# A change to a kernel

A Trainium2 kernel in raw Bass for eight cores. Each change is traced through the code before it is run; then its result is given, and at the end why.

## The reference

~~~python
import math
import jax, jax.numpy as jnp
from jax import lax
import numpy as np
D_MODEL = 1024
BATCH = 8
SEQ = 4096
DEPTH = 4
HEAD_DIM = 64
ATTN_WIDTH = 3 * D_MODEL // 4
ATTN_HEADS = ATTN_WIDTH // HEAD_DIM
DILATED_GROUPS = ((128, 1), (512, 4), (2048, 16))
HEADS_PER_GROUP = ATTN_HEADS // len(DILATED_GROUPS)
ATTN_BLOCK = 128
ROT_DIM = HEAD_DIM // 4
ROPE_THETA = 500000.0
CONV_WIDTH = D_MODEL // 2
CONV_K = 3
SG_WIDTH = D_MODEL // 2
SG_CHUNK = 128
SG_GROUPS = 4
SG_GROUP_CH = SG_WIDTH // SG_GROUPS
N_BRANCH = 3
D_FF = 4 * D_MODEL
PLE_DIM = 256
RMS_EPS = 1e-6
LN_EPS = 1e-5
IN_WIDTH = 3 * ATTN_WIDTH + 3 * CONV_WIDTH + 2 * SG_WIDTH + N_BRANCH * D_MODEL
kernel_name = 'hybrid_gated_dilated_conv_sgu_trunk'
def rms_norm(x, g):
    xf = x.astype(jnp.float32)
    y = xf * lax.rsqrt(jnp.mean(xf * xf, axis=-1, keepdims=True) + RMS_EPS)
    return (y * g.astype(jnp.float32)).astype(x.dtype)
def layer_norm(x, g, b):
    xf = x.astype(jnp.float32)
    mu = jnp.mean(xf, axis=-1, keepdims=True)
    xc = xf - mu
    y = xc * lax.rsqrt(jnp.mean(xc * xc, axis=-1, keepdims=True) + LN_EPS)
    return (y * g.astype(jnp.float32) + b.astype(jnp.float32)).astype(x.dtype)
def rotary_partial(t, cos, sin):
    half = ROT_DIM // 2
    x1 = t[..., :half]
    x2 = t[..., half:ROT_DIM]
    rot = jnp.concatenate([x1 * cos - x2 * sin, x2 * cos + x1 * sin], axis=-1)
    return jnp.concatenate([rot, t[..., ROT_DIM:]], axis=-1)
def dilated_causal_attention(q, k, v, window, dilation):
    bsz, S, H, E = q.shape
    span = window // dilation
    assert span <= ATTN_BLOCK
    unit = dilation * ATTN_BLOCK
    L = -(-S // unit) * unit
    M = L // dilation
    NB = M // ATTN_BLOCK
    def to_blocks(t):
        t = jnp.pad(t, ((0, 0), (0, L - S), (0, 0), (0, 0)))
        t = t.reshape(bsz, M, dilation, H, E).transpose(0, 2, 3, 1, 4)
        return t.reshape(bsz, dilation, H, NB, ATTN_BLOCK, E)
    def with_prev(t):
        prev = jnp.pad(t, ((0, 0), (0, 0), (0, 0), (1, 0), (0, 0), (0, 0)))[:, :, :, :-1]
        return jnp.concatenate([prev, t], axis=-2)
    qb = to_blocks(q)
    kw = with_prev(to_blocks(k))
    vw = with_prev(to_blocks(v))
    s = jnp.einsum('brhnqe,brhnke->brhnqk', qb, kw).astype(jnp.float32) * (HEAD_DIM ** -0.5)
    qi = jnp.arange(ATTN_BLOCK)[:, None]
    kj = jnp.arange(2 * ATTN_BLOCK)[None, :]
    dist = qi + ATTN_BLOCK - kj
    band = (dist >= 0) & (dist <= span)
    blk = jnp.arange(NB)[:, None, None]
    mask = band[None] & (blk * ATTN_BLOCK + kj[None] - ATTN_BLOCK >= 0)
    s = jnp.where(mask, s, -jnp.inf)
    lse = jax.nn.logsumexp(s, axis=-1)
    probs = jnp.exp(s - lse[..., None])
    o = jnp.einsum('brhnqk,brhnke->brhnqe', probs.astype(v.dtype), vw)
    o = o.reshape(bsz, dilation, H, M, E).transpose(0, 3, 1, 2, 4).reshape(bsz, L, H, E)[:, :S]
    lse = lse.reshape(bsz, dilation, H, M).transpose(0, 3, 1, 2).reshape(bsz, L, H)[:, :S]
    return o, lse
def dilated_mixture(q, k, v):
    outs, lses = [], []
    for g, (window, dilation) in enumerate(DILATED_GROUPS):
        sl = slice(g * HEADS_PER_GROUP, (g + 1) * HEADS_PER_GROUP)
        o, l = dilated_causal_attention(q[:, :, sl], k[:, :, sl], v[:, :, sl], window, dilation)
        outs.append(o)
        lses.append(l)
    alpha = jax.nn.softmax(jnp.stack(lses, axis=0), axis=0)
    ya = jnp.concatenate([o * alpha[g][..., None].astype(o.dtype) for g, o in enumerate(outs)], axis=2)
    bsz, S = q.shape[0], q.shape[1]
    return ya.reshape(bsz, S, ATTN_WIDTH)
def short_conv(z, w):
    C = z.shape[-1]
    return lax.conv_general_dilated(z, w[:, None, :].astype(z.dtype), window_strides=(1,),
                                    padding=[(CONV_K - 1, 0)],
                                    dimension_numbers=('NWC', 'WIO', 'NWC'),
                                    feature_group_count=C)
def spatial_gating(zs, ln_g, ln_b, w_s, b_s):
    bsz, S, _ = zs.shape
    zs = jax.nn.gelu(zs, approximate=False)
    u, v = zs[..., :SG_WIDTH], zs[..., SG_WIDTH:]
    v = layer_norm(v, ln_g, ln_b)
    v = v.reshape(bsz, S // SG_CHUNK, SG_CHUNK, SG_GROUPS, SG_GROUP_CH)
    causal = jnp.tril(jnp.ones((SG_CHUNK, SG_CHUNK), dtype=bool))
    w = jnp.where(causal[None], w_s, jnp.zeros_like(w_s))
    sv = jnp.einsum('gts,bnsgc->bntgc', w, v) + b_s.T[None, None, :, :, None]
    return u * sv.reshape(bsz, S, SG_WIDTH)
def setup_inputs(seed: int = 0) -> dict:
    key = jax.random.key(seed)
    ks = jax.random.split(key, 24)
    def nrm(k, shape, scale):
        return jax.random.normal(k, shape, dtype=jnp.float32) * scale
    def gain(k, shape):
        return 1.0 + 0.05 * jax.random.normal(k, shape, dtype=jnp.float32)
    x = nrm(ks[0], (BATCH, SEQ, D_MODEL), 1.0)
    p = nrm(ks[1], (DEPTH, BATCH, SEQ, PLE_DIM), 1.0)
    offsets = jax.random.randint(ks[2], (BATCH, 1), 0, 1024, dtype=jnp.int32)
    positions = offsets + jnp.arange(SEQ, dtype=jnp.int32)[None, :]
    return {
        'x': x,
        'p': p,
        'positions': positions,
        'norm_mix_g': gain(ks[3], (DEPTH, D_MODEL)),
        'w_in': nrm(ks[4], (DEPTH, D_MODEL, IN_WIDTH), D_MODEL ** -0.5),
        'conv_w': nrm(ks[5], (DEPTH, CONV_K, CONV_WIDTH), CONV_K ** -0.5),
        'sg_ln_g': gain(ks[6], (DEPTH, SG_WIDTH)),
        'sg_ln_b': nrm(ks[7], (DEPTH, SG_WIDTH), 0.02),
        'sg_w': nrm(ks[8], (DEPTH, SG_GROUPS, SG_CHUNK, SG_CHUNK), SG_CHUNK ** -0.5),
        'sg_b': gain(ks[9], (DEPTH, SG_GROUPS, SG_CHUNK)),
        'w_branch_a': nrm(ks[10], (DEPTH, ATTN_WIDTH, D_MODEL), ATTN_WIDTH ** -0.5),
        'w_branch_b': nrm(ks[11], (DEPTH, CONV_WIDTH, D_MODEL), CONV_WIDTH ** -0.5),
        'w_branch_c': nrm(ks[12], (DEPTH, SG_WIDTH, D_MODEL), SG_WIDTH ** -0.5),
        'w_out': nrm(ks[13], (DEPTH, D_MODEL, D_MODEL), 0.5 * D_MODEL ** -0.5),
        'norm_mlp_g': gain(ks[14], (DEPTH, D_MODEL)),
        'w_up': nrm(ks[15], (DEPTH, D_MODEL, D_FF), D_MODEL ** -0.5),
        'w_down': nrm(ks[16], (DEPTH, D_FF, D_MODEL), 0.5 * D_FF ** -0.5),
        'norm_ple_g': gain(ks[17], (DEPTH, D_MODEL)),
        'w_ple_gate': nrm(ks[18], (DEPTH, D_MODEL, D_MODEL), D_MODEL ** -0.5),
        'w_ple_proj': nrm(ks[19], (DEPTH, PLE_DIM, D_MODEL), 0.5 * PLE_DIM ** -0.5),
        'norm_final_g': gain(ks[20], (D_MODEL,)),
    }
def reference(x, p, positions, norm_mix_g, w_in, conv_w, sg_ln_g, sg_ln_b, sg_w, sg_b,
              w_branch_a, w_branch_b, w_branch_c, w_out, norm_mlp_g, w_up, w_down,
              norm_ple_g, w_ple_gate, w_ple_proj, norm_final_g):
    bsz, S, _ = x.shape
    inv_freq = ROPE_THETA ** (-(jnp.arange(0, ROT_DIM, 2, dtype=jnp.float32) / ROT_DIM))
    ang = positions.astype(jnp.float32)[..., None] * inv_freq
    cos = jnp.cos(ang)[:, :, None, :].astype(x.dtype)
    sin = jnp.sin(ang)[:, :, None, :].astype(x.dtype)
    widths = [ATTN_WIDTH, ATTN_WIDTH, ATTN_WIDTH, CONV_WIDTH, CONV_WIDTH, CONV_WIDTH, 2 * SG_WIDTH]
    splits = [int(c) for c in np.cumsum(widths)]
    h = x
    for i in range(DEPTH):
        a = rms_norm(h, norm_mix_g[i])
        z = a @ w_in[i]
        zq, zk, zv, zx, zb, zc, zs, zg = jnp.split(z, splits, axis=-1)
        q = rotary_partial(zq.reshape(bsz, S, ATTN_HEADS, HEAD_DIM), cos, sin)
        k = rotary_partial(zk.reshape(bsz, S, ATTN_HEADS, HEAD_DIM), cos, sin)
        v = zv.reshape(bsz, S, ATTN_HEADS, HEAD_DIM)
        ya = dilated_mixture(q, k, v)
        yb = zb * short_conv(zc * zx, conv_w[i])
        yc = spatial_gating(zs, sg_ln_g[i], sg_ln_b[i], sg_w[i], sg_b[i])
        gates = jax.nn.sigmoid(zg.reshape(bsz, S, N_BRANCH, D_MODEL))
        m = (gates[:, :, 0] * (ya @ w_branch_a[i])
             + gates[:, :, 1] * (yb @ w_branch_b[i])
             + gates[:, :, 2] * (yc @ w_branch_c[i]))
        h = h + m @ w_out[i]
        c = rms_norm(h, norm_mlp_g[i])
        h = h + jnp.square(jax.nn.relu(c @ w_up[i])) @ w_down[i]
        e = rms_norm(h, norm_ple_g[i])
        h = h + jax.nn.sigmoid(e @ w_ple_gate[i]) * (p[i] @ w_ple_proj[i])
    return rms_norm(h, norm_final_g)
~~~

## The kernel

This version passes the check below. Parts that the changes do not touch are left out, as marked.

~~~python
import math
from contextlib import ExitStack
import numpy as np
import concourse.bass as bass
import concourse.mybir as mybir
from concourse.bass_utils import run_bass_kernel_spmd
F32 = mybir.dt.float32
BF16 = mybir.dt.bfloat16
I32 = mybir.dt.int32
AF = mybir.ActivationFunctionType
ALU = mybir.AluOpType
S = 4096
D = 1024
T = 512
NT = S // T
NB = S // 128
KC = D // 128
NL = 4
INW = 7936
DFF = 4096
PLE = 256
DILS = (1, 4, 16)
RMS_EPS = 1e-6
LN_EPS = 1e-5
C_Q, C_K, C_V = 0, 768, 1536
C_X, C_B, C_C = 2304, 2816, 3328
C_SU, C_SV = 3840, 4352
C_G = 4864
ENGS = ("pe", "act", "dve", "pool", "sp")
NSP = 100
NPL = 40
class Res:
    __slots__ = ("writers", "readers", "bw", "br", "part", "excl")
    def __init__(self):
        self.writers = {}
        self.readers = {}
        self.bw = {}
        self.br = {}
        self.part = False
        self.excl = False
def merge(dst, src):
    for k, v in src.items():
        if dst.get(k, 0) < v:
            dst[k] = v
class Prog:
    def __init__(self, nc):
        self.nc = nc
        self.streams = {e: [] for e in ENGS}
        self.count = {e: 0 for e in ENGS}
        self.seen = {e: {} for e in ENGS}
        self.semh = {}
        self.res = {}
        self.rr = {"sp": 0, "pool": 0}
        for i in range(NSP):
            self.count["d%d" % i] = 0
        for i in range(NPL):
            self.count["p%d" % i] = 0
    def R(self, *key):
        r = self.res.get(key)
        if r is None:
            r = self.res[key] = Res()
        return r
    def _deps(self, eng, reads, writes, parts, extra=None):
# ... lines 64 to 91 left out
        st = self.streams[eng]
# ... lines 93 to 107 left out
    def op(self, eng, fn, reads=(), writes=(), parts=()):
        self._deps(eng, reads, writes, parts)
        self.count[eng] += 1
        v = self.count[eng]
        self.streams[eng].append(("o", fn, eng, 1))
        self._mark(eng, v, reads, writes, parts)
    def dma(self, out, in_, reads=(), writes=(), parts=(), q="sp", tr=False):
        n = NSP if q == "sp" else NPL
        i = self.rr[q]
        self.rr[q] = (i + 1) % n
        sem = ("d%d" if q == "sp" else "p%d") % i
        self._deps(q, reads, writes, parts, {sem: self.count[sem]})
        self.count[sem] += 16
        v = self.count[sem]
        if tr:
            self.streams[q].append(("o", lambda e, o=out, i_=in_: e.dma_start_transpose(out=o, in_=i_), sem, 16))
        else:
            self.streams[q].append(("o", lambda e, o=out, i_=in_: e.dma_start(out=o, in_=i_), sem, 16))
        self._mark(sem, v, reads, writes, parts)
    def drain(self):
        for e in ENGS:
            seen = self.seen[e]
            for k, v in self.count.items():
                if k == e and e == "pe":
                    continue
                if v > 0 and seen.get(k, 0) < v:
                    self.streams[e].append(("w", k, v))
                    seen[k] = v
    def emit(self):
        nc = self.nc
        with ExitStack() as es:
            for k in self.count:
                self.semh[k] = es.enter_context(nc.semaphore("s_" + str(k)))
            block = es.enter_context(nc.Block())
            def replay(e, name):
                semh = self.semh
                for it in self.streams[name]:
                    if it[0] == "w":
                        e.wait_ge(semh[it[1]], it[2])
                    else:
                        ins = it[1](e)
                        ins.then_inc(semh[it[2]], it[3])
            @block.tensor
            def _(e):
                replay(e, "pe")
            @block.scalar
            def _(e):
                replay(e, "act")
            @block.vector
            def _(e):
                replay(e, "dve")
            @block.gpsimd
            def _(e):
                replay(e, "pool")
            @block.sync
            def _(e):
                replay(e, "sp")
class Tile:
    __slots__ = ("h", "off", "n", "r")
    def __getitem__(self, k):
        return self.h[k]
class Mem:
    def __init__(self, nc, lo=16640, hi=229312):
        self.nc = nc
        self.free_ = [(lo, hi)]
        self.ghost = []
        self.n = 0
        self.low = hi - lo
    def tile(self, shape, dtype, name="t", top=False, r=None):
        esz = 2 if dtype == BF16 else 4
        n = esz * int(np.prod(shape[1:]))
        n = (n + 63) // 64 * 64
        order = range(len(self.free_) - 1, -1, -1) if top else range(len(self.free_))
        for i in order:
            a, b = self.free_[i]
            if b - a >= n:
                off = b - n if top else a
                new = (a, b - n) if top else (a + n, b)
                if new[1] > new[0]:
                    self.free_[i] = new
                else:
                    del self.free_[i]
                break
        else:
            assert False, ("SBUF full", name, n, self.free_)
        self.low = min(self.low, sum(b - a for a, b in self.free_))
        t = Tile()
        self.n += 1
        t.h = self.nc.alloc_sbuf_tensor_at("%s_%d" % (name, self.n), list(shape), dtype, offset=off)
        t.off, t.n = off, n
        t.r = r if r is not None else Res()
        keep = []
        for (a, b, res) in self.ghost:
            if a < off + n and off < b:
                for d in (res.writers, res.bw, res.readers, res.br):
                    merge(t.r.writers, d)
                if a < off:
                    keep.append((a, off, res))
                if b > off + n:
                    keep.append((off + n, b, res))
            else:
                keep.append((a, b, res))
        self.ghost = keep
        return t
    def free(self, *ts):
        for t in ts:
            if isinstance(t, (list, tuple)):
                self.free(*t)
                continue
            if isinstance(t, Slots):
                self.free(*t.t)
                continue
            self.ghost.append((t.off, t.off + t.n, t.r))
            fr = sorted(self.free_ + [(t.off, t.off + t.n)])
            out = []
            for a, b in fr:
                if out and out[-1][1] == a:
                    out[-1] = (out[-1][0], b)
                else:
                    out.append((a, b))
            self.free_ = out
class Slots:
    def __init__(self, M, n, shape, dtype, name, top=False):
        self.t = [M.tile(shape, dtype, name, top) for _ in range(n)]
        self.i = -1
        self.n = n
    def next(self):
        self.i = (self.i + 1) % self.n
        return self.t[self.i]
def build_program(nl=NL):
    nc = bass.Bass("TRN2", target_bir_lowering=False)
    P = Prog(nc)
    M = Mem(nc)
    def din(name, shape, dt=F32):
        return nc.dram_tensor(name, list(shape), dt, kind="ExternalInput").ap()
    def dscr(name, shape, dt):
        return nc.dram_tensor(name, list(shape), dt, kind="Internal").ap()
    x_in = din("x", [S, D])
# ... lines 246 to 261 left out
    tril = din("tril", [128, 128])
    maskd = din("mask", [128, 128], I32)
    invf = din("invf", [128, 8])
    out = nc.dram_tensor("out", [S, D], F32, kind="ExternalOutput").ap()
# ... lines 266 to 272 left out
    PW = [nc.alloc_psum_tensor("ps%d" % i, [128, 1024], F32) for i in range(4)]
    PSR = [P.R("ps", i) for i in range(8)]
    for r_ in PSR:
        r_.excl = True
    class Bank:
        def __init__(self, i):
            self.i = i
            self.r = PSR[i]
        def ap(self, a=0, b=512):
            o = (self.i % 2) * 512
            return PW[self.i // 2][:, o + a:o + b]
    rot = {}
    def bank(lo=0, hi=8):
        i = rot.get((lo, hi), lo)
        rot[(lo, hi)] = lo + (i + 1 - lo) % (hi - lo)
        return Bank(i)
    def pair(lo=0, hi=4):
        i = rot.get(("p", lo, hi), lo)
        rot[("p", lo, hi)] = lo + (i + 1 - lo) % (hi - lo)
        return PW[i], [PSR[2 * i], PSR[2 * i + 1]]
    def mm(outs, reads, writes):
        def fn(e):
            ins = None
            for (o, a, b, s0, s1) in outs:
                ins = e.matmul(o, lhsT=a, rhs=b, start=s0, stop=s1, skip_group_check=True)
            return ins
        P.op("pe", fn, reads=reads, writes=writes)
    def chain(o, pairs):
        n = len(pairs)
        return [(o, a, b, i == 0, i == n - 1) for i, (a, b) in enumerate(pairs)]
    def act(out_, in_, func, reads, writes=(), parts=(), scale=1.0, accum=None):
        if accum is None:
            P.op("act", lambda e: e.activation(out=out_, in_=in_, func=func, scale=scale), reads, writes, parts)
        else:
            P.op("act", lambda e: e.activation(out=out_, in_=in_, func=func, scale=scale, accum_out=accum), reads, writes, parts)
    def tt(eng, out_, a, b, op, reads, writes=(), parts=()):
        P.op(eng, lambda e: e.tensor_tensor(out=out_, in0=a, in1=b, op=op), reads, writes, parts)
    def ts(eng, out_, a, s1, op0, reads, writes=(), parts=(), s2=None, op1=None):
        if op1 is None:
            P.op(eng, lambda e: e.tensor_scalar(out=out_, in0=a, scalar1=s1, scalar2=None, op0=op0), reads, writes, parts)
        else:
            P.op(eng, lambda e: e.tensor_scalar(out=out_, in0=a, scalar1=s1, scalar2=s2, op0=op0, op1=op1), reads, writes, parts)
    def stt(out_, a, s, b, op0, op1, reads, writes=(), parts=()):
        P.op("dve", lambda e: e.scalar_tensor_tensor(out=out_, in0=a, scalar=s, in1=b, op0=op0, op1=op1), reads, writes, parts)
    X = M.tile([128, KC, S], BF16, "X")
    XR = [Res() for _ in range(NT)]
    onesb = M.tile([128, 128], BF16, "ones")
    maskb = M.tile([128, 128], I32, "mask")
    trilf = M.tile([128, 128], F32, "tril")
    cwsb = M.tile([128, NL, 4, 3], F32, "cw")
    lnsb = M.tile([128, NL, 2, 4], F32, "ln")
    nhalf = M.tile([128, 4], F32, "nh")
    P.op("dve", lambda e: e.memset(onesb[:], 1.0), writes=[onesb.r])
    P.op("pool", lambda e: e.memset(nhalf[:], -0.5), writes=[nhalf.r])
    def consts():
        P.dma(trilf[:], tril, writes=[trilf.r])
        P.dma(lnsb[:], lngb, writes=[lnsb.r])
        P.dma(maskb[:], maskd, writes=[maskb.r])
        P.dma(cwsb[:], convw, writes=[cwsb.r])
    trr = P.R("trD")
    def wload(dst, src, k0, kn, c0, cn, res, dk=0, dc=0, part=True, after=()):
        s3 = src.rearrange("(kc p) n -> p kc n", p=128)
        P.dma(dst[:, dk:dk + kn, dc:dc + cn], s3[:, k0:k0 + kn, c0:c0 + cn], reads=after,
              **({"parts": [res]} if part else {"writes": [res]}), q="pool")
    def trig_load():
        pi = M.tile([128, 96], I32, "pi")
        iv = M.tile([128, 8], F32, "iv")
        P.dma(pi[:], pos, writes=[pi.r])
        P.dma(iv[:], invf, writes=[iv.r])
        return pi, iv
    def trig(pi, iv):
        pf = M.tile([128, 96], F32, "pf")
        ang = M.tile([128, 96, 8], F32, "ang")
        t1 = M.tile([128, 96, 8], F32, "t1")
        ki = M.tile([128, 96, 8], I32, "ki")
        kf = M.tile([128, 96, 8], F32, "kf")
        tr = M.tile([128, 96, 24], F32, "tr")
        P.op("dve", lambda e: e.tensor_copy(out=pf[:], in_=pi[:]), [pi.r], [pf.r])
        tt("dve", ang[:], pf[:].unsqueeze(2).broadcast_to([128, 96, 8]), iv[:].unsqueeze(1).broadcast_to([128, 96, 8]),
           ALU.mult, [pf.r, iv.r], [ang.r])
        c1 = 6.28125
        c2 = 2.0 * math.pi - 6.28125
        for which, (sk, sa) in enumerate(((0.0, 0.0), (0.25, 0.5 * math.pi))):
            ts("dve", t1[:], ang[:], 1.0 / (2.0 * math.pi), ALU.mult, [ang.r], [t1.r], s2=sk, op1=ALU.add)
            P.op("dve", lambda e: e.tensor_copy(out=ki[:], in_=t1[:]), [t1.r], [ki.r])
            P.op("dve", lambda e: e.tensor_copy(out=kf[:], in_=ki[:]), [ki.r], [kf.r])
            stt(t1[:], kf[:], -c1, ang[:], ALU.mult, ALU.add, [kf.r, ang.r], [t1.r])
            stt(t1[:], kf[:], -c2, t1[:], ALU.mult, ALU.add, [kf.r, t1.r], [t1.r])
            ts("dve", t1[:], t1[:], sa, ALU.add, [t1.r], [t1.r], s2=3.1415925, op1=ALU.min)
            ts("dve", t1[:], t1[:], -3.1415925, ALU.max, [t1.r], [t1.r])
            for o in ((16,) if which == 0 else (0, 8)):
                act(tr[:, :, o:o + 8], t1[:], AF.Sin, [t1.r], parts=[tr.r])
        M.free(pi, iv, pf, ang, t1, ki, kf)
        return tr
    def gain_tile(i):
        g = M.tile([128, D], F32, "gain")
        P.dma(g[:], gains[i].broadcast_to([128, D]), writes=[g.r])
        return g
    class Norm:
        def __init__(self):
            self.junk = M.tile([128, D], BF16, "junk")
            self.st = Slots(M, 4, [128, 16], F32, "nst")
        def free(self):
            M.free(self.junk, self.st)
        def stats(self, h):
            st = self.st.next()
            act(self.junk[:], h[:], AF.Square, [h.r], [self.junk.r, st.r], scale=1.0 / 32.0, accum=st[:, 0:1])
            ts("pool", st[:, 1:2], st[:, 0:1], RMS_EPS, ALU.add, [st.r], [st.r])
            tt("pool", st[:, 2:3], st[:, 1:2], nhalf[:, 0:1], ALU.pow, [st.r, nhalf.r], [st.r])
            return st
        def apply(self, h, st, g, o):
            stt(o[:], h[:], st[:, 2:3], g[:], ALU.mult, ALU.mult, [h.r, st.r, g.r], [o.r])
    def to_x(blk, b):
        P.dma(X[:, :, b * 128:(b + 1) * 128], blk[:], reads=[blk.r], parts=[XR[b // 4]], tr=True)
    class A1W:
        def __init__(self, l):
            self.l = l
            n = self.n = 1 if l == 0 else 2
            self.su = [M.tile([128, KC, 128 * n], BF16, "wsu", top=True) for _ in range(4 // n)]
            self.sv = None
            self.g = [None, None, None]
            for c in range(4 // n):
                wload(self.su[c], w_in[l], 0, KC, C_SU + 128 * n * c, 128 * n, self.su[c].r)
        def u(self, c, kc):
            o = c % self.n * 128
            return self.su[c // self.n][:, kc, o:o + 128]
        def second(self, after=()):
            self.sv = M.tile([128, KC, 512], BF16, "wsv", top=True)
            wload(self.sv, w_in[self.l], 0, KC, C_SV, 512, self.sv.r, after=after)
        def group(self, g, after=()):
            w = M.tile([128, KC, 768], BF16, "wqkv", top=True)
            for i, c in enumerate((C_Q, C_K, C_V)):
                wload(w, w_in[self.l], 0, KC, c + 256 * g, 256, w.r, 0, 256 * i, after=after)
            self.g[g] = w
    def phase_a1(l, W, first, tail, tr):
        def trload(g):
            P.dma(tr[:, 32 * g:32 * g + 32, :].rearrange("p a b -> p (a b)"), trD[:, 768 * g:768 * g + 768], reads=[trr], parts=[tr.r])
        if l > 0:
            tr = M.tile([128, 96, 24], F32, "tr")
            trload(0)
        wsf = M.tile([128, 4, 128], F32, "wsf")
        sgbs = M.tile([128, 4, 128], F32, "sgb")
        def sgload():
            P.dma(wsf[:], sgwT[l].rearrange("g s t -> s g t"), writes=[wsf.r])
            P.dma(sgbs[:].rearrange("p a b -> p (a b)"), sgb[l].broadcast_to([128, 512]), writes=[sgbs.r])
# ... lines 418 to 437 left out
        wsb = M.tile([128, 4, 128], BF16, "wsb")
        bias = M.tile([128, 4, 128], F32, "sbias")
# ... lines 440 to 537 left out
        if first is not None:
            first.free()
        for bi in range(4):
            qkv(2, bi)
        spatial(*pend)
        M.free(W.su, W.sv, W.g[0], wsf, wsb, sgbs, bias, uts, gvs, vbs, sts, tts_, ycs)
        W.group(1)
        for bi in range(4, NB):
            qkv(2, bi)
        M.free(W.g[2])
        st2 = A2W(l)
        st2.aload(0)
        for bi in range(NB):
            qkv(1, bi)
            if bi > 1:
                st2.apiece()
        M.free(W.g[1], tr, qks, vvs, ras, rbs)
        return st2
    class A2W:
        def __init__(self, l):
            WI = w_in[l]
            csl = Slots(M, 3, [128, KC, 256], BF16, "wcv")
            wsl = Slots(M, 2, [128, KC, 256], BF16, "wst")
            self.sl = csl.t + wsl.t
            def wblock(k):
                w = wsl.next() if k[0] == "g" else csl.next()
                c = {"g": C_G, "x": C_X, "c": C_C, "b": C_B}[k[0]]
                wload(w, WI, 0, KC, c + 256 * k[1], 256, w.r)
                return w
            plan = []
            gate = [(g // 2, g % 2, t) for g in range(24) for t in range(NT)]
            gi = 0
            def take(n):
                nonlocal gi
                r = gate[gi:gi + n]
                gi += n
                return [("g",) + u for u in r]
            for seg in range(6):
                if seg % 3 == 2:
                    plan += take(48)
                else:
                    c = (seg // 3) * 2 + seg % 3
                    for t in range(NT):
                        plan += [("x", c, t), ("c", c, t)] + take(1) + [("b", c, t)] + take(2)
            got = {}
            def issue(k):
                if k not in got:
                    got[k] = wblock(k)
            def need(k):
                if k[0] == "g":
                    if k[1] < 11:
                        issue(("g", k[1] + 1))
                    if k[1] == 4:
                        for c in "xcb":
                            issue((c, 1))
                return got[k]
            self.plan, self.need = plan, need
            for k in (("x", 0), ("c", 0), ("g", 0), ("b", 0)):
                issue(k)
            self.qs = Slots(M, 2, [128, 1, S], BF16, "q")
            self.ks = Slots(M, 2, [128, 1, S], BF16, "k")
            self.vs = Slots(M, 2, [128, 32, 128], BF16, "v")
            self.order = [(cc, g) for cc in range(2) for g in (2, 1, 0)]
            self.loaded = {}
            self.aq = []
        def aload(self, i):
            if i >= len(self.order) or i in self.loaded:
                return
            cc, g = self.order[i]
            q, k, v = self.qs.next(), self.ks.next(), self.vs.next()
            self.aq.append(lambda: P.dma(v[:].rearrange("p b c -> p (b c)"), vD[g, cc], reads=[P.R("vD", g, cc)], writes=[v.r]))
            for s0 in range(0, S, T):
                for t_, c0 in ((q, cc * 128), (k, 256 + cc * 128)):
                    self.aq.append(lambda t_=t_, c0=c0, s0=s0: P.dma(
                        t_[:, :, s0:s0 + T], qkD[g][s0:s0 + T, c0:c0 + 128], reads=[P.R("qkD", g)], parts=[t_.r], tr=True))
            self.loaded[i] = (q, k, v)
        def apiece(self, n=1):
            for _ in range(n):
                if self.aq:
                    self.aq.pop(0)()
    def phase_a2(l, st2):
        zxs = Slots(M, 2, [128, T], F32, "zx")
# ... lines 620 to 622 left out
        gos = Slots(M, 6, [128, T], BF16, "go")
        plan, need = st2.plan, st2.need
        st = {}
        def unit(u):
            kind = u[0]
            ps = bank(4, 8)
            if kind == "g":
                w = need(("g", u[1]))
# ... lines 631 to 663 left out
        U2 = M.tile([128, S], BF16, "U2")
        U1 = M.tile([128, S], BF16, "U1")
        Dn = M.tile([128, S], F32, "Dn")
# ... lines 667 to 719 left out
            def fn(e, mms=mms):
                ins = None
                for (o, a, b, s0, s1, pb) in mms:
                    kw = {"tile_position": (0, pb)} if pb else {}
                    ins = e.matmul(o, lhsT=a, rhs=b, start=s0, stop=s1, skip_group_check=True, **kw)
                return ins
# ... lines 726 to 751 left out
        lead, tail = 4, 36
        pos_ = [lead + int(round(s * (len(plan) - lead - tail) / len(steps))) for s in range(len(steps))]
        ctxs = {}
        prev = None
        si = 0
        mw = MergeW(l)
        for ui, u in enumerate(plan):
            if si > 82 and ui % 4 == 0 and len(mw.todo) > 6:
                mw.piece([gos.t[gos.i].r])
            while si < len(steps) and pos_[si] == ui:
                i, j = steps[si]
                if j == 0:
                    ctxs[i] = {}
                if j == 0:
                    apiece(len(st2.aq))
                qk_step(i, j, ctxs[i])
                if j == 2:
                    aload(i + 1)
                if prev is not None:
                    pv_step(prev[0], prev[1], ctxs[prev[0]])
                    if prev == (4, 15):
                        M.free([s_.t[0] for s_ in (st2.qs, st2.ks, st2.vs)])
                prev = (i, j)
                si += 1
            unit(u)
            apiece()
            if si == len(steps) and prev is not None and ui > pos_[-1]:
                pv_step(prev[0], prev[1], ctxs[prev[0]])
                prev = None
                M.free([s_.t[1] for s_ in (st2.qs, st2.ks, st2.vs)], U2, U1, Dn, pts, rcs, yas)
                mw.begin()
                mw.g0 = []
                cnt_ = 0
            elif si == len(steps) and prev is None:
                cnt_ += 1
                if cnt_ in (14, 18):
                    mw.piece([gos.t[gos.i].r])
                if cnt_ == 2:
                    mw.y0 = mw.yload(0)
                mw.ypiece()
                if cnt_ in (10, 12):
                    mw.g0.append(mw.gload(len(mw.g0)))
        M.free(st2.sl, zxs, ubs, acs, ybs, gos)
        return mw
    class MergeW:
        def __init__(self, l):
            self.wa, self.wb, self.wc, self.wo = [], [], [], []
            self.place = []
            self.yq = []
            self.todo = [(self.wa, w_a[l], k) for k in (0, 2, 4)] + [(self.wb, w_b[l], k) for k in (0, 2)]
            self.todo += [(self.wc, w_c[l], k) for k in (0, 2)] + [(self.wo, w_out[l], k) for k in (0, 2, 4, 6)]
        def begin(self):
            self.ysl = Slots(M, 2, [128, 14, T], BF16, "y", top=True)
            self.gsl = Slots(M, 4, [128, 3, T], BF16, "g", top=True)
            for i in range(len(self.todo)):
                self.place.append(M.tile([128, 2, D], BF16, "wm", i < 2))
        def piece(self, after=()):
            if self.todo:
                ws, src, k0 = self.todo.pop(0)
                w = self.place.pop(0) if self.place else M.tile([128, 2, D], BF16, "wm", True)
                wload(w, src, k0, 2, 0, D, w.r, part=False, after=after)
                ws.append(w)
        def yload(self, t):
            y = self.ysl.next()
            for k in range(0, 14, 2):
                self.yq.append(lambda k=k, y=y, t=t: P.dma(y[:, k:k + 2, :], yD[t][:, k:k + 2, :], reads=[P.R("yD", t)], parts=[y.r]))
            return y
        def ypiece(self, n=1):
            for _ in range(n):
                if self.yq:
                    self.yq.pop(0)()
        def gload(self, i):
            gt = self.gsl.next()
            P.dma(gt[:], gD[i // 8, i % 8], reads=[P.R("gD", i // 8, i % 8)], writes=[gt.r])
            return gt
    def phase_m(l, hsrc, mw):
        wa, wb_, wc_, wo = mw.wa, mw.wb, mw.wc, mw.wo
        ysl, gsl, yload, gload = mw.ysl, mw.gsl, mw.yload, mw.gload
# ... lines 830 to 832 left out
        prs = Slots(M, 5, [128, T], F32, "pr")
        csl = Slots(M, 2, [128, D], BF16, "c")
        nrm = Norm()
        def hload(b):
            h = hsl.next()
            P.dma(h[:], hsrc[b * 128:(b + 1) * 128, :], reads=[P.R("hD", b)], writes=[h.r])
            return h
# ... lines 840 to 843 left out
        def fin():
            if pend:
                h, st, b = pend.pop(0)
                c = csl.next()
                nrm.apply(h, st, g, c)
                to_x(c, b)
        def wout(b, mT):
            h = hq.pop(b)
            for half in range(2):
                ps = bank()
                bb = b % 4
                mm(chain(ps.ap(), [(mT[:, kc, bb * 128:(bb + 1) * 128], wo[kc // 2][:, kc % 2, half * 512:(half + 1) * 512]) for kc in range(KC)]),
                   [mT.r] + [w.r for w in wo], [ps.r])
                stt(h[:, half * 512:(half + 1) * 512], ps.ap(), 0.5, h[:, half * 512:(half + 1) * 512], ALU.mult, ALU.add,
                    [ps.r, h.r], [h.r])
            P.dma(hD[b * 128:(b + 1) * 128, :], h[:], reads=[h.r], writes=[P.R("hD", b)])
            st = nrm.stats(h)
            pend.append((h, st, b))
        mprev = None
        for t in range(NT + 1):
            if t < NT:
                y = ys.pop(t)
                mT = msl.next()
            for oc in range(8):
                if t < NT:
                    i = t * 8 + oc
                    gt = gq.pop(0)
                    if i + 2 < NT * 8:
                        gq.append(gload(i + 2))
                    if oc == 1 and t + 1 < NT:
                        ys[t + 1] = yload(t + 1)
                    mw.ypiece(2)
                    if t == 0 and oc > 3:
                        mw.piece()
                    pr = []
                    for bi, (w, k0, kn) in enumerate(((wa, 0, 6), (wb_, 6, 4), (wc_, 10, 4))):
                        ps = bank()
                        mm(chain(ps.ap(), [(w[kc // 2][:, kc % 2, oc * 128:(oc + 1) * 128], y[:, k0 + kc, :]) for kc in range(kn)]),
                           [y.r] + [v.r for v in w], [ps.r])
                        p_ = prs.next()
                        stt(p_[:], gt[:, bi, :], 1.0, ps.ap(), ALU.add, ALU.mult, [gt.r, ps.r], [p_.r])
                        pr.append(p_)
                    tt("pool", pr[0][:], pr[0][:], pr[1][:], ALU.add, [pr[0].r, pr[1].r], [pr[0].r])
                    tt("pool", mT[:, oc, :], pr[0][:], pr[2][:], ALU.add, [pr[0].r, pr[2].r], parts=[mT.r])
                if t == 0 and oc > 5:
                    hq[oc - 6] = hload(oc - 6)
                if t > 0 and oc in (2, 4, 6, 7):
                    b = (t - 1) * 4 + (2, 4, 6, 7).index(oc)
                    if len(pend) > 1:
                        fin()
                    if b + 2 < NB:
                        hq[b + 2] = hload(b + 2)
                    wout(b, mprev)
            if t < NT:
                mprev = mT
            if t == NT - 1:
                M.free(ysl, gsl, prs, wa, wb_, wc_)
                up = UpW(l)
        M.free(wo, msl)
        def tail():
            if pend:
                fin()
                if not pend:
                    M.free(hsl, csl, g)
                    nrm.free()
        return up, tail
    class UpW:
        def __init__(self, l):
            self.l = l
            self.sl = Slots(M, 4, [128, KC, 256], BF16, "wup")
            self.got = []
            for _ in range(2):
                self.issue()
        def issue(self):
            i = len(self.got)
            if i < 16:
                w = self.sl.next()
                wload(w, w_up[self.l], 0, KC, i * 256, 256, w.r, part=False)
                self.got.append(w)
    class FLoad:
        def __init__(self):
            self.sl = Slots(M, 4, [128, 16, 128], BF16, "fb", top=True)
            self.q = []
        def load(self, i):
            if i < 2 * NB:
                f = self.sl.next()
                b, hf = i // 2, i % 2
                P.dma(f[:], fD[b][:, 16 * hf:16 * hf + 16, :], reads=[P.R("fD", b, hf)], writes=[f.r])
                self.q.append(f)
    def phase_u(l, up, mtail):
        fsl = Slots(M, 6, [128, 4, 2, 128], BF16, "f")
        rsl = Slots(M, 3, [128, T], F32, "rl")
        wd, wg, wp = [], [], []
        def resident(n):
            for _ in range(n):
                if len(wd) < 16:
                    w = M.tile([128, 2, D], BF16, "wd", True)
                    wload(w, w_down[l], 2 * len(wd), 2, 0, D, w.r, part=False)
                    wd.append(w)
                elif len(wg) < 4:
                    w = M.tile([128, 2, D], BF16, "wg", True)
                    wload(w, w_pg[l], 2 * len(wg), 2, 0, D, w.r, part=False)
                    wg.append(w)
                elif len(wp) < 1:
                    w = M.tile([128, 2, D], BF16, "wp", True)
                    wload(w, w_pe[l], 0, 2, 0, D, w.r, part=False)
                    wp.append(w)
        fb = FLoad()
        seq = [(0, t) for t in range(6)] + [(1, t) for t in range(6)] + [(0, 6), (0, 7), (1, 6), (1, 7)]
        seq += [(k, t) for k in range(2, 16) for t in range(NT)]
        done = -1
        for n, (blk, t) in enumerate(seq):
            if blk > done:
                done = blk
                while len(up.got) <= min(15, blk + 2):
                    up.issue()
                if blk >= 2:
                    resident(2 if blk < 10 else 1)
            if n in (1, 3):
                mtail()
            if (blk, t) == (12, 0):
                fb.load(0)
            if (blk, t) == (15, 3):
                fb.load(1)
            if (blk, t) == (15, 6):
                fb.load(2)
            w = up.got[blk]
            f = fsl.next()
            for ci in range(2):
                ps = bank()
                mm(chain(ps.ap(), [(w[:, kc, ci * 128:(ci + 1) * 128], X[:, kc, t * T:(t + 1) * T]) for kc in range(KC)]), [w.r, XR[t]], [ps.r])
                r_ = rsl.next()
                act(r_[:], ps.ap(), AF.Relu, [ps.r], [r_.r])
                rv = r_[:].rearrange("p (b t) -> p b t", t=128)
                tt("dve", f[:, :, ci, :], rv, rv, ALU.mult, [r_.r], parts=[f.r])
            for bb in range(4):
                b = 4 * t + bb
                P.dma(fD[b][:, 2 * blk:2 * blk + 2, :], f[:, bb, :, :], reads=[f.r], parts=[P.R("fD", b, blk // 8)])
        resident(21)
        M.free(up.sl, fsl, rsl)
        return wd, wg, wp, fb
    def phase_dp(l, ws, last):
        wd, wg, wp, fb = ws
        fsl, fq, fload = fb.sl, fb.q, fb.load
        fload(3)
        g1 = gain_tile(l * 3 + 2)
        g2 = gain_tile(NL * 3 if last else (l + 1) * 3)
        hsl = Slots(M, 4, [128, D], F32, "h")
        esl = Slots(M, 1, [128, D], BF16, "e")
        ets = Slots(M, 2, [128, KC, 128], BF16, "eT")
        psl = Slots(M, 2, [128, 2, 128], BF16, "pb")
        ths = Slots(M, 1, [128, D], F32, "th")
        osl = ths if last else Slots(M, 1, [128, D], BF16, "o")
        nrm = Norm()
        nw = []
        def hload(b):
            h = hsl.next()
            P.dma(h[:], hD[b * 128:(b + 1) * 128, :], reads=[P.R("hD", b)], writes=[h.r])
            return h
        hq = {0: hload(0)}
        ctx = {}
        def d_block(b, hook=None):
            pb = psl.next()
            P.dma(pb[:], pT[l].rearrange("(c p) s -> p c s", p=128)[:, :, b * 128:(b + 1) * 128], writes=[pb.r], q="pool")
            ps, pr = pair()
            for kp in range(16):
                if kp % 8 == 0:
                    f = fq.pop(0)
                    if b + kp > 0:
                        fload(2 * b + kp // 8 + 3)
                w = wd[kp]
                o = []
                for k2 in range(2):
                    kc = 2 * kp + k2
                    for half in range(2):
                        o.append((ps[:, half * 512:(half + 1) * 512], f[:, kc % 16, :], w[:, k2, half * 512:(half + 1) * 512],
                                  kc == 0, kc == 31))
                mm(o, [f.r, w.r], pr)
                if b == NB - 1 and not last:
                    if kp == 1:
                        M.free(wd[0:2])
                        nw.append(A1W(l + 1))
                    elif kp == 3:
                        M.free(wd[2:4])
                        nw[0].second()
                        hook()
                    elif kp == 9:
                        M.free(wd[4:10])
                        nw[0].group(0)
                    elif kp == 15:
                        M.free(wd[10:16])
            h = hq.pop(b)
            if b + 1 < NB:
                hq[b + 1] = hload(b + 1)
            tt("dve", h[:], ps[:], h[:], ALU.add, pr + [h.r], [h.r])
            st = nrm.stats(h)
            e = esl.next()
            nrm.apply(h, st, g1, e)
            eT = ets.next()
            P.dma(eT[:], e[:], reads=[e.r], writes=[eT.r], tr=True)
            ctx[b] = (h, eT, pb)
        def p_block(b):
            h, eT, pb = ctx.pop(b)
            ps, pr = pair()
            o = []
            for half in range(2):
                o += chain(ps[:, half * 512:(half + 1) * 512],
                           [(eT[:, kc, :], wg[kc // 2][:, kc % 2, half * 512:(half + 1) * 512]) for kc in range(KC)])
            mm(o, [eT.r] + [w.r for w in wg], pr)
            p2, pr2 = pair()
            o = []
            for half in range(2):
                o += chain(p2[:, half * 512:(half + 1) * 512],
                           [(pb[:, kc, :], wp[0][:, kc, half * 512:(half + 1) * 512]) for kc in range(2)])
            mm(o, [pb.r, wp[0].r], pr2)
            return lambda: p_vec(b, h, ps, pr, p2, pr2)
        def p_vec(b, h, ps, pr, p2, pr2):
            th = ths.next()
            act(th[:], ps[:], AF.Tanh, pr, [th.r], scale=0.5)
            stt(th[:], th[:], 1.0, p2[:], ALU.add, ALU.mult, [th.r] + pr2, [th.r])
            stt(h[:], th[:], 0.5, h[:], ALU.mult, ALU.add, [th.r, h.r], [h.r])
            st = nrm.stats(h)
            o_ = osl.next()
            nrm.apply(h, st, g2, o_)
            if last:
                P.dma(out[b * 128:(b + 1) * 128, :], o_[:], reads=[o_.r], writes=[P.R("out", b)])
            else:
                P.dma(hD[b * 128:(b + 1) * 128, :], h[:], reads=[h.r], writes=[P.R("hD", b)])
                to_x(o_, b)
        vec = None
        for b in range(NB):
            d_block(b, vec)
            if b > 0:
                vec = p_block(b - 1)
                if b != NB - 2 or last:
                    vec()
        if last:
            M.free(wd)
        M.free(fsl)
        def tail():
            p_block(NB - 1)()
            M.free(wg, wp, hsl, esl, ets, psl, osl, g1, g2)
            if not last:
                M.free(ths)
            nrm.free()
        if last:
            tail()
            return None, None
        return nw[0], tail
    class First:
        def __init__(self):
            self.g = None
            self.hsl = Slots(M, 5, [128, D], F32, "h")
            self.osl = Slots(M, 4, [128, D], BF16, "o")
            self.nrm = Norm()
            self.h = {}
            self.todo = []
            self.load(0)
            self.g = gain_tile(0)
            for b in range(1, 4):
                self.load(b)
        def load(self, b):
            h = self.h[b] = self.hsl.next()
            P.dma(h[:], x_in[b * 128:(b + 1) * 128, :], writes=[h.r])
        def stats(self, b):
            h = self.h.pop(b)
            self.todo.append((b, h, self.nrm.stats(h)))
        def apply(self):
            b, h, st = self.todo.pop(0)
            o = self.osl.next()
            self.nrm.apply(h, st, self.g, o)
            to_x(o, b)
            if b > 3 and b + 5 < NB:
                self.load(b + 5)
            return o
        def free(self):
            M.free(self.g, self.hsl, self.osl)
            self.nrm.free()
    first = First()
    trg = trig_load()
    W = A1W(0)
    for b in range(4):
        first.stats(b)
    for b in range(4):
        o3 = first.apply()
    W.second([o3.r])
    W.group(0, [XR[0]])
    for b in range(4, 9):
        first.load(b)
    tr0 = trig(*trg)
    tail = None
    for l in range(nl):
        st2 = phase_a1(l, W, first if l == 0 else None, tail, tr0)
        mw = phase_a2(l, st2)
        up, mtail = phase_m(l, x_in if l == 0 else hD, mw)
        ws = phase_u(l, up, mtail)
        W, tail = phase_dp(l, ws, l == nl - 1)
    P.drain()
    P.emit()
    return nc, P
def _consts():
    s = np.arange(128)[:, None]
    t = np.arange(128)[None, :]
    tril = (s <= t).astype(np.float32)
    cur = s <= t
    prev = s >= t
# ... lines 1150 to 1152 left out
    return tril, mask, np.ascontiguousarray(np.tile(inv_freq[None, :], (128, 1)))
def _order():
    cols = []
    for dil in DILS:
        nb = NB // dil
        for bi in range(NB):
            cols.append(bi // nb + dil * (128 * (bi % nb) + np.arange(128)))
    return np.stack(cols, axis=1)
_CACHE = {}
def _prep_shared(inp):
    f = lambda a: np.ascontiguousarray(np.asarray(a, dtype=np.float32))
    tril, mask, invf = _consts()
    gl = []
    for l in range(NL):
# ... lines 1167 to 1183 left out
def _prep_core(inp, b):
    x = np.asarray(inp["x"], np.float32)
    p = np.asarray(inp["p"], np.float32)
    posn = np.asarray(inp["positions"], np.int32)
    return {"x": np.ascontiguousarray(x[b]), "pT": np.ascontiguousarray(p[:, b].transpose(0, 2, 1)),
            "pos": np.ascontiguousarray(posn[b][_order()])}
# ... lines 1190 to 1202 left out
def kernel(**inputs):
    o, _ = run(inputs)
    return o
~~~

## The check

Each version is built for the chip and then run in the instruction-level simulator with its race detector on. The run must end, and the outputs must be finite and agree with the reference within bounds. A version can fail by a data race, a semaphore race, a deadlock, NaN or inf, wrong values, a read of memory that it has not written, or a refusal by the build. The simulator fills memory that was never written with NaN and refuses most reads of bytes that still belong to an earlier tile. The race detector takes semaphore waits and drains, with what follows from them, as order. Queue order serves between TensorE's matmuls and transposes, except in the row-tile case below; on another engine it does not order a compute instruction's write after an earlier compute instruction's read, whatever the distance. It also counts as data races, when nothing orders them, two engines on one PSUM bank and 32-partition quadrant, reads included; two matmuls from different row tiles of one tiling mode into one bank and quadrant; and two Pool instructions in which different Q7 cores both read or both write the same 16 partitions, the cores being counted from each operand's start partition. A wait on an engine's compute instruction covers its earlier compute instructions. Most reads of SBUF or PSUM bytes last written under another tensor's name are refused, padding included.

## Change 1, to the kernel above

~~~diff
--- before.py
+++ after.py
@@ -325,7 +325,6 @@
     P.op("dve", lambda e: e.memset(onesb[:], 1.0), writes=[onesb.r])
     P.op("pool", lambda e: e.memset(nhalf[:], -0.5), writes=[nhalf.r])
     def consts():
-        P.dma(trilf[:], tril, writes=[trilf.r])
         P.dma(lnsb[:], lngb, writes=[lnsb.r])
         P.dma(maskb[:], maskd, writes=[maskb.r])
         P.dma(cwsb[:], convw, writes=[cwsb.r])
@@ -572,13 +571,11 @@
                 r = gate[gi:gi + n]
                 gi += n
                 return [("g",) + u for u in r]
-            for seg in range(6):
-                if seg % 3 == 2:
-                    plan += take(48)
-                else:
-                    c = (seg // 3) * 2 + seg % 3
+            for half in range(2):
+                for c in (2 * half, 2 * half + 1):
                     for t in range(NT):
-                        plan += [("x", c, t), ("c", c, t)] + take(1) + [("b", c, t)] + take(2)
+                        plan += [("x", c, t), ("c", c, t)] + take(1) + [("b", c, t)] + take(1 + (t % 4 == 3))
+                plan += take(44 if half == 0 else len(gate))
             got = {}
             def issue(k):
                 if k not in got:
@@ -587,9 +584,8 @@
                 if k[0] == "g":
                     if k[1] < 11:
                         issue(("g", k[1] + 1))
-                    if k[1] == 4:
-                        for c in "xcb":
-                            issue((c, 1))
+                    if k[1] in (3, 4, 5):
+                        issue(("xcb"[k[1] - 3], 1))
                 return got[k]
             self.plan, self.need = plan, need
             for k in (("x", 0), ("c", 0), ("g", 0), ("b", 0)):
@@ -784,7 +780,7 @@
                 cnt_ = 0
             elif si == len(steps) and prev is None:
                 cnt_ += 1
-                if cnt_ in (14, 18):
+                if cnt_ > 12 and cnt_ % 3 == 2:
                     mw.piece([gos.t[gos.i].r])
                 if cnt_ == 2:
                     mw.y0 = mw.yload(0)
@@ -873,7 +869,7 @@
                     if oc == 1 and t + 1 < NT:
                         ys[t + 1] = yload(t + 1)
                     mw.ypiece(2)
-                    if t == 0 and oc > 3:
+                    if t == 0:
                         mw.piece()
                     pr = []
                     for bi, (w, k0, kn) in enumerate(((wa, 0, 6), (wb_, 6, 4), (wc_, 10, 4))):
@@ -885,6 +881,9 @@
                         pr.append(p_)
                     tt("pool", pr[0][:], pr[0][:], pr[1][:], ALU.add, [pr[0].r, pr[1].r], [pr[0].r])
                     tt("pool", mT[:, oc, :], pr[0][:], pr[2][:], ALU.add, [pr[0].r, pr[2].r], parts=[mT.r])
+                if t == NT - 1 and oc == 1:
+                    M.free(ysl.t[(t - 1) % 2])
+                    up = UpW(l)
                 if t == 0 and oc > 5:
                     hq[oc - 6] = hload(oc - 6)
                 if t > 0 and oc in (2, 4, 6, 7):
@@ -897,8 +896,8 @@
             if t < NT:
                 mprev = mT
             if t == NT - 1:
-                M.free(ysl, gsl, prs, wa, wb_, wc_)
-                up = UpW(l)
+                M.free(ysl.t[t % 2], gsl, prs, wa, wb_, wc_)
+                up.more(1)
         M.free(wo, msl)
         def tail():
             if pend:
@@ -910,14 +909,17 @@
     class UpW:
         def __init__(self, l):
             self.l = l
-            self.sl = Slots(M, 4, [128, KC, 256], BF16, "wup")
+            self.t = []
             self.got = []
-            for _ in range(2):
-                self.issue()
+            self.more(3)
+            self.issue()
+            self.issue()
+        def more(self, n):
+            self.t += [M.tile([128, KC, 256], BF16, "wup") for _ in range(n)]
         def issue(self):
             i = len(self.got)
             if i < 16:
-                w = self.sl.next()
+                w = self.t[i % 4]
                 wload(w, w_up[self.l], 0, KC, i * 256, 256, w.r, part=False)
                 self.got.append(w)
     class FLoad:
@@ -980,7 +982,7 @@
                 b = 4 * t + bb
                 P.dma(fD[b][:, 2 * blk:2 * blk + 2, :], f[:, bb, :, :], reads=[f.r], parts=[P.R("fD", b, blk // 8)])
         resident(21)
-        M.free(up.sl, fsl, rsl)
+        M.free(up.t, fsl, rsl)
         return wd, wg, wp, fb
     def phase_dp(l, ws, last):
         wd, wg, wp, fb = ws
@@ -990,8 +992,8 @@
         g2 = gain_tile(NL * 3 if last else (l + 1) * 3)
         hsl = Slots(M, 4, [128, D], F32, "h")
         esl = Slots(M, 1, [128, D], BF16, "e")
-        ets = Slots(M, 2, [128, KC, 128], BF16, "eT")
-        psl = Slots(M, 2, [128, 2, 128], BF16, "pb")
+        ets = Slots(M, 3 if last else 2, [128, KC, 128], BF16, "eT")
+        psl = Slots(M, 3 if last else 2, [128, 2, 128], BF16, "pb")
         ths = Slots(M, 1, [128, D], F32, "th")
         osl = ths if last else Slots(M, 1, [128, D], BF16, "o")
         nrm = Norm()
@@ -1073,10 +1075,15 @@
         vec = None
         for b in range(NB):
             d_block(b, vec)
+            if last and b == NB - 2:
+                continue
+            if last and b == NB - 1:
+                p_block(b - 2)()
             if b > 0:
                 vec = p_block(b - 1)
-                if b != NB - 2 or last:
+                if b != NB - 2:
                     vec()
+        rot[(0, 8)] = 2 * rot[("p", 0, 4)]
         if last:
             M.free(wd)
         M.free(fsl)
@@ -1102,9 +1109,9 @@
             self.g = gain_tile(0)
             for b in range(1, 4):
                 self.load(b)
-        def load(self, b):
+        def load(self, b, after=()):
             h = self.h[b] = self.hsl.next()
-            P.dma(h[:], x_in[b * 128:(b + 1) * 128, :], writes=[h.r])
+            P.dma(h[:], x_in[b * 128:(b + 1) * 128, :], reads=after, writes=[h.r])
         def stats(self, b):
             h = self.h.pop(b)
             self.todo.append((b, h, self.nrm.stats(h)))
@@ -1116,20 +1123,41 @@
             if b > 3 and b + 5 < NB:
                 self.load(b + 5)
             return o
+        def apply_pe(self, ident):
+            b, h, st = self.todo.pop(0)
+            o = self.osl.next()
+            self.nrm.apply(h, st, self.g, o)
+            for half in range(2):
+                ps = bank()
+                mm([(ps.ap(128 * k, 128 * k + 128), o[:, (4 * half + k) * 128:(4 * half + k + 1) * 128], ident[:], True, True)
+                    for k in range(4)], [o.r, ident.r], [ps.r])
+                xo = X[:, 4 * half:4 * half + 4, b * 128:(b + 1) * 128]
+                pi_ = ps.ap().rearrange("p (k t) -> p k t", t=128)
+                if half == 0:
+                    act(xo, pi_, AF.Copy, [ps.r], parts=[XR[0]])
+                else:
+                    P.op("dve", lambda e: e.tensor_copy(out=xo, in_=pi_), [ps.r], parts=[XR[0]])
+            return o
         def free(self):
             M.free(self.g, self.hsl, self.osl)
             self.nrm.free()
+    P.dma(trilf[:], tril, writes=[trilf.r])
+    ident = M.tile([128, 128], BF16, "ident")
+    P.op("dve", lambda e: e.tensor_copy(out=ident[:, 0:1], in_=trilf[:, 0:1]), [trilf.r], parts=[ident.r])
+    tt("dve", ident[:, 1:128], trilf[:, 1:128], trilf[:, 0:127], ALU.subtract, [trilf.r], parts=[ident.r])
     first = First()
     trg = trig_load()
     W = A1W(0)
     for b in range(4):
         first.stats(b)
     for b in range(4):
-        o3 = first.apply()
-    W.second([o3.r])
-    W.group(0, [XR[0]])
+        o3 = first.apply_pe(ident)
+        if b == 2:
+            W.second([o3.r])
+    W.group(0, [o3.r])
+    M.free(ident)
     for b in range(4, 9):
-        first.load(b)
+        first.load(b, [XR[0]] if b > 4 else [])
     tr0 = trig(*trg)
     tail = None
     for l in range(nl):
~~~

### Trace

1. Hunks in order.
 - `consts()` loses the `trilf` load, which moves to the top level.
 - A2W `plan` gets a new gate distribution, and `need` issues block 1 of x, c, b at gate blocks 3, 4, 5 (slots `csl`).
 - phase_a2 runs `mw.piece` at more values of `cnt_`; phase_m calls it for every `oc` of t=0.
 - phase_m frees one `ysl` slot early and builds UpW with three tiles, then `more(1)`; phase_u frees `up.t`.
 - phase_dp: three `eT` and `pb` slots when last, p_block(29) deferred, and `rot[(0, 8)]` set.
 - First: `load` gains `after`; `apply_pe` transposes through PSUM; `ident` is built, used and freed.

2. Does the plan still hold every unit? `gate` has 24*8 = 192 entries. One c takes 8 + 8 + 2 = 18 gates, so a half takes 36. The first half adds 44, giving gi=80; the second reaches 116, and `take(len(gate))` slices the remaining 76. Conv units are 4*8*3 = 96. The length is 288, as before, so `pos_` keeps its values.

3. Is a conv block asked for before it is issued, or overwritten early? Slots are x0:0, c0:1, b0:2, so x1, c1, b1 reuse 0, 1, 2. Their old reads belong to c=0,1, which end at gate 36. Gate 48 is the first of block 3 and issues x1; gate 64 issues c1. Gate 80 is block 5: the second half begins x, c, then `take(1)`, which is gate 80, then b. So b1 is issued one unit before ("b",2,0). The body of `unit` is left out; the printed gate branch asks only for its own block. Gate block k+1 lands in the slot of k-1, already consumed, through the tracked `w.r`.

4. Pieces. With 96 steps (an inference from the (i, j) pairs; the construction is left out) the last position is 249 and `begin` runs at ui=250. Pieces before it, at ui=220 to 236, take five of eleven. Then cnt_ reaches 37, and 14, 17, 20, 23, 26, 29 take the other six, wc before wo; 32 and 35 find `todo` empty. `place` holds exactly six tiles. If another step count leaves some over, phase_m at t=0 has eight more calls. `after` only adds a read of a `gos` tile written earlier in emission.

5. Is the early-freed y slot still in use? yload(t) sits in slot t%2: y0 from `mw.y0`, the rest at oc==1. At t=7, oc=1 the code frees slot 0, holding y6, whose last matmuls were emitted at t=6, oc=7. y7 is slot 1. Its seven pieces entered `yq` at t=6, oc=1 and left two per `oc`, so no delayed closure writes slot 0. `Mem.tile` merges the ghost's readers and writers into the new `t.r`, and `wload` with `part=False` must respect them. Three wup tiles need 3*4096 = 12288 bytes and the slot gives 14*512*2 = 14336, so they fit without any other hole.

6. `self.t[i % 4]` with three tiles: the constructor issues i=0 and 1 only. phase_u issues i=2 and 3 after `more(1)` ran at the end of t=7. The second free, `ysl.t[7 % 2]`, is slot 1, so nothing is freed twice.

7. Space in the last phase_dp. Permanent tiles: 65536+256+512+512+192+128+64 = 67200 of 212672, leaving 145472. Residents 21*4096 = 86016, fb 16384, gains 8192, h 16384, e 2048, eT 6144, pb 1536, th 4096, Norm 2304: 143104. That leaves 2368 bytes. Does fragmentation eat it? Three wup tiles at the bottom of the former y hole make, once freed, a middle gap near 14336 bytes, and the low gaps together are near 28736. First fit puts g1, g2 and four h (24576), e and one eT in the low ones. Two eT, three pb, th, junk and nst need about 12 KiB in the middle. This fits on that layout; the left-out allocations keep it from being exact.

8. Next layer: `wsv` needs 8192 contiguous bytes from wd[2:4]. fb 0-3 and wd0 are taken from the top first, and a split between wd0 and wd1 would do no harm. Each `su` is only 4096, and wd2 and wd3 stay adjacent. A residual layout risk remains.

9. Deferred p_block. At b=30, last: d_block(30), `continue`. At b=31: d_block(31), p_block(29), p_block(30), then the tail does 31. Live h tiles are 29, 30, 31 in slots 1, 2, 3 of four. The three eT and pb slots hold the three blocks. h31 was prefetched at b=30 and nothing loads after it. For other layers, b=30 keeps its vec for the hook, as the condition `b != NB - 2` says.

10. `rot[(0, 8)] = 2 * rot[("p", 0, 4)]` yields 0, 2, 4 or 6, a valid bank. Banks remain protected by their PSR entries.

11. Is `ident` right? `tril` is (s <= t). Column 0 is s==0; column j is (s<=j)-(s<=j-1), hence s==j. The two writes cover columns 0 and 1:128, so every byte is written. `trilf` is loaded before both reads.

12. apply_pe: K is 128 tokens, M 128 channels, N 128 tokens; out is channels by tokens, matching `X[:, kc, token]`. Four 512-byte outputs fill one bank, each `start=True`. The Trainium skill's PSUM page says such a start clears bits, not data, over the bank; nothing accumulates here, so all four survive. Both operands are bf16 in SBUF; ScalarE and VectorE may read PSUM.

13. Late binding: streams are replayed in `emit`, and the dve lambda captures `xo` and `pi_`. Those names change with `half`, but the lambda is made only at half==1, the last trip, in a frame of its own per call. The act branch passes its values as arguments.

14. Order: both writers use `parts=[XR[0]]` on disjoint kc ranges, and blocks 0-3 all belong to XR[0]. `o.r` is read by pe before the `osl` slot returns. The `ident` ghost carries its pe reads into any tile over it. Loads b=5..8 read XR[0] after all its writers were emitted, so no cycle appears. b=4 takes the fifth, fresh h slot.

15. Weighing: no access was found without a tracked wait, and the values agree. The riskiest new access is wup written over y6, closed by the ghost merge in `Mem.tile`. What remains is a tight allocation that cannot be fully summed. The forecast is a pass.

Verdict before the run: it passes the check (chance of passing: 84 in 100).

### Result

The version passed the check. It also gave the right result on a Trainium2 chip.

## Why change 1 passed

A near version gave wrong values:

~~~text
output 0 (8, 4096, 1024): relative error 3.758e-02 (under 2e-2 is asked for); farthest at (7, 3765, 611): -1.3969902992248535 for -0.019262095913290977
~~~

From that version to this one:

~~~diff
--- before.py
+++ after.py
@@ -573,8 +573,7 @@
                 return [("g",) + u for u in r]
             for half in range(2):
-                plan += take(2 if half == 0 else 1)
                 for c in (2 * half, 2 * half + 1):
                     for t in range(NT):
-                        plan += [("x", c, t), ("c", c, t)] + take(1) + [("b", c, t)] + take(1 + t % 2)
+                        plan += [("x", c, t), ("c", c, t)] + take(1) + [("b", c, t)] + take(1 + (t % 4 == 3))
                 plan += take(44 if half == 0 else len(gate))
             got = {}
@@ -994,6 +993,6 @@
         hsl = Slots(M, 4, [128, D], F32, "h")
         esl = Slots(M, 1, [128, D], BF16, "e")
-        ets = Slots(M, 2, [128, KC, 128], BF16, "eT")
-        psl = Slots(M, 2, [128, 2, 128], BF16, "pb")
+        ets = Slots(M, 3 if last else 2, [128, KC, 128], BF16, "eT")
+        psl = Slots(M, 3 if last else 2, [128, 2, 128], BF16, "pb")
         ths = Slots(M, 1, [128, D], F32, "th")
         osl = ths if last else Slots(M, 1, [128, D], BF16, "o")
~~~

The easiest place to break is the deferred block 29 in the last layer. At `b == NB - 2` the loop hits `continue`. At b=31 `d_block` runs first, and only then come `p_block(b - 2)()` and `p_block(b - 1)`. So `ctx` holds eT and pb of blocks 29, 30 and 31 at once. `Slots(M, 3 if last else 2, ...)` gives slots 2, 0 and 1. The four `hsl` slots put their h tiles in 1, 2 and 3.

The near version had two slots for both. Block 31 takes slot 31 % 2 = 1, which is also block 29's. `Slots.next` does not check that a tile is still awaited, and the accesses are emitted and tracked as ordinary ordered ones. `p_block(29)` therefore multiplies block 31's eT and pb, then adds the result to block 29's h. This gives finite wrong values and no race.

The message fits: row 3765 lies in 3712 to 3839, which is block 29, and the relative error is 3.758e-02. The rule comes from the code: slots must cover every block live in `ctx`.

The gate plan also differs, but both forms issue all 192 gates, and both issue block 1 of x, c and b before its use in the printed order. It likely plays no part. No run isolates either hunk.

The trace in hindsight. The forecast was right. Step 9 decided it: it counted three live blocks against "three eT and pb slots" and four h slots, which recounts as slots 2, 0, 1 and 1, 2, 3. Step 15 named the wup tile over y6 as riskiest, while the near version's fault lay in step 9's slots.

Step 4 rested on an inferred 96 steps. Steps 7 and 8 rested on an inferred memory layout, though step 7's 2368 spare bytes recount. Step 3 left the body of `unit` open. The pass settles that the allocation fits and that the plan and piece order give right values.

To carry over. When a change postpones the consumer of rotating buffers, count at the latest point how many blocks are live in each `Slots` and compare with its slot number, since dependency tracking orders an early overwrite but does not prevent it.
